# A change to a kernel

A Trainium2 kernel in raw Bass. Each change is traced through the code before it is run; then its result is given, and at the end why.

## The inputs

From the reference program:

~~~python
D_MODEL = 1024
BATCH = 1
SEQ = 1024
DEPTH = 1
CHUNK = 64
Q_BLOCK = 128
MEM_LEN = 256
NORM_EPS = 1e-6
MIX_WIDTH = D_MODEL
MLA_WIDTH = MIX_WIDTH // 2
RWKV_WIDTH = MIX_WIDTH - MLA_WIDTH
MLA_HEADS = 8
MLA_V_DIM = MLA_WIDTH // MLA_HEADS
MLA_NOPE_DIM = MLA_V_DIM
MLA_ROPE_DIM = MLA_NOPE_DIM // 2
MLA_Q_RANK = 3 * D_MODEL // 16
MLA_KV_RANK = D_MODEL // 8
ROPE_THETA = 10000.0
RWKV_HEAD = 64
RWKV_HEADS = RWKV_WIDTH // RWKV_HEAD
DECAY_RANK = 32
ICL_RANK = 32
GATE_RANK = 96
VRES_RANK = 32
GN_EPS = 64e-5
CA_HEADS = 4
CA_HEAD_DIM = D_MODEL // CA_HEADS
D_FF = 4 * D_MODEL
MLA_COLS = MLA_Q_RANK + MLA_KV_RANK + MLA_ROPE_DIM
RWKV_COLS0 = 3 * RWKV_WIDTH + DECAY_RANK + ICL_RANK + GATE_RANK
RWKV_COLS = RWKV_COLS0 + VRES_RANK
IN_COLS0 = MLA_COLS + RWKV_COLS0
IN_COLS = MLA_COLS + RWKV_COLS
kernel_name = "hybrid_mla_rwkv7_stream_encoder"
~~~

The reference program's inputs, by name, type and shape:

~~~text
x: float32 [1, 1024, 1024]
mem: float32 [1, 256, 1024]
positions: int32 [1, 1024]
mix_norm: float32 [1, 1024]
w_in_first: float32 [1024, 2048]
w_in_rest: float32 [0, 1024, 2080]
shift_mu_first: float32 [1696]
shift_mu_rest: float32 [0, 1728]
mla_q_norm: float32 [1, 192]
mla_w_uq: float32 [1, 192, 768]
mla_kv_norm: float32 [1, 128]
mla_w_ukv: float32 [1, 128, 1024]
mla_out_norm: float32 [1, 512]
rwkv_w0: float32 [1, 512]
rwkv_w2: float32 [1, 32, 512]
rwkv_a0: float32 [1, 512]
rwkv_a2: float32 [1, 32, 512]
rwkv_g2: float32 [1, 96, 512]
rwkv_v0: float32 [0, 512]
rwkv_v2: float32 [0, 32, 512]
rwkv_k_k: float32 [1, 512]
rwkv_k_a: float32 [1, 512]
rwkv_r_k: float32 [1, 8, 64]
rwkv_ln_w: float32 [1, 512]
rwkv_ln_b: float32 [1, 512]
w_out: float32 [1, 1024, 1024]
ca_norm: float32 [1, 1024]
mem_norm: float32 [1024]
ca_wq: float32 [1, 1024, 1024]
ca_wkv: float32 [1, 1024, 2048]
ca_wo: float32 [1, 1024, 1024]
mlp_norm: float32 [1, 1024]
mlp_w_up: float32 [1, 1024, 4096]
mlp_w_down: float32 [1, 4096, 1024]
final_norm: float32 [1024]
~~~

## The kernel

This version passes the check below. Parts that the changes do not touch are left out, as marked.

~~~python
from contextlib import ExitStack
import math
import numpy as np
import concourse.bass as bass
from concourse import mybir
F32 = mybir.dt.float32
F32R = mybir.dt.float32r
I32 = mybir.dt.int32
ACT = mybir.ActivationFunctionType
ALU = mybir.AluOpType
AX_X = mybir.AxisListType.X
P = 128
D = 1024
S = 1024
KT = D // P
NW = S // P
HALF = 512
MEM = 256
CH = 64
NC = S // CH
HD = 64
BLK = 16
LEVELS = 2
SUBST = (range(0, 8), range(8, BLK - 1))
PAD = BLK * (P + 1)
MLA_HEADS = 8
PAIRS = 4
CA_HEADS = 4
QR, KVR, ROPE = 192, 128, 32
EPS = 1e-6
GN_EPS = 64e-5
EXPM05 = math.exp(-0.5)
MLA_SCALE = (HD + ROPE) ** -0.5
CA_SCALE = 256 ** -0.5
MAGIC = 12582912.0
T_CQ, T_CQWA, T_CKV, T_GK, T_R, T_K, T_V = 0, 1, 2, 3, 4, 8, 12
V_MIX, V_CA, V_MLP, V_FIN, V_MEM, V_MU = 0, 8, 16, 24, 32, 40
V_QN, V_KVN, V_ON = 56, 58, 59
V_W0, V_A0, V_KK, V_KA, V_RK, V_LW, V_LB = 63, 67, 71, 75, 79, 83, 87
NV = 91
C_ID, C_MS, C_ML, C_BQ, C_SEL, C_E1, C_E2, C_BO, C_BM, C_RA, C_RB = (
    0, 128, 512, 640, 896, 1152, 1280, 1408, 1536, 1664, 1792)
C_GE, C_ONE, C_INV, C_SGN, C_NH, C_PI2 = 1920, 1921, 1922, 1923, 1924, 1940
NCON = 1941
U_IN, U_OUT, U_MK, U_MV, U_Q, U_O, U_MLP = 0, 16, 24, 32, 40, 48, 56
UNITS = U_MLP + 64
FILL = 6
PROJ_TILE = [T_CQ, T_CQWA, T_CKV, T_GK] + [t + p for p in range(PAIRS) for t in (T_R, T_K, T_V)]
MEM_UNITS = U_Q - U_MK
def constants():
    c = np.zeros((P, NCON), np.float32)
    i = np.arange(P)
    part, free = i[:, None], i[None, :]
    same = part // CH == free // CH
    c[:, C_ID:C_ID + P] = np.eye(P)
    for n in range(3):
        c[:, C_MS + P * n:C_MS + P * n + P] = same & ((part < free) if n == 1 else (part <= free))
    c[:, C_ML:C_ML + P] = same & (free < part)
    for n in range(LEVELS):
        m = BLK << n
        c[:, C_BQ + P * n:C_BQ + P * n + P] = (
            (part // (2 * m) == free // (2 * m)) & (part % (2 * m) < m) & (free % (2 * m) >= m))
    for h in range(2):
        c[:, C_SEL + P * h:C_SEL + P * h + P] = (free < HD) & (part == free + HD * h)
    r = np.arange(ROPE)
    half = ROPE // 2
    for base in (64, 96):
        c[96 + r, C_E1 + base + r] = 1.0
        c[96 + half + r[:half], C_E2 + base + r[:half]] = -1.0
        c[96 + r[:half], C_E2 + base + half + r[:half]] = 1.0
    c[:, C_BO:C_BO + P] = same
    c[:, C_BM:C_BM + P] = same / HD
    c[:, C_GE] = GN_EPS
    c[:, C_ONE] = 1.0
    inv = (10000.0 ** (-np.arange(0, ROPE, 2) / ROPE)).astype(np.float32)
    c[:, C_INV] = inv[i % half]
    c[:, C_SGN] = np.where(i % ROPE < half, -1.0, 1.0)
    c[0, C_RA:C_RA + P] = i < CH
    c[0, C_RB:C_RB + P] = np.where(i >= CH, -1e30, 0.0)
    c[:, C_NH:C_NH + 16] = -0.5
    c[:, C_PI2] = math.pi / 2
    return c
BESIDE = 6
SLOTS = 44
POST = 0
RP_SET = 6
SPLITS = ((10, 4), (14, 2))
QUOTA = (13, 13, 11, 10, 8, 8, 6, 6, 5)
def fill_plan():
    plan, left, u, half, owed = {}, 24, FILL, 1, 0
    for h in range(MLA_HEADS):
        for slot in range(len(QUOTA)):
            owed += QUOTA[slot] if h < BESIDE else 0
            n = min(owed, left) if u < U_OUT else 0
            owed -= n
            left -= n
            end = None
            if u < U_OUT and left == 0:
                end = (u, half)
                left, u, half = 24, u + (half == 0), 1 - half
            plan[h, slot] = (n, end)
    return plan, [(u, 1)] * (u < U_OUT and left < 24)
FILLS, UNFILLED = fill_plan()
class Steps:
    def __init__(self, semaphore, names):
        self.sem, self.names, self.n = semaphore, names, len(names)
        self.pos = {name: i + 1 for i, name in enumerate(names)}
        assert len(self.pos) == self.n
        self.next = 0
    def at(self, name, turn=0):
        return (turn + 1) * self.n + self.pos[name]
    def one(self, name):
        assert self.names[self.next % self.n] == name, (self.names[self.next % self.n], name)
        self.next += 1
        return 1
def build(nc, x_t, mem_t, pos, wall, vecs, con_d, headw, wv_d, lora_d, out_t):
    with ExitStack() as ctx:
        def sb(name, shape, dt=F32):
            return ctx.enter_context(nc.sbuf_tensor(name, shape, dt))
        def overlay(*specs):
            made, size = [], 0
            for name, shape, dt in specs:
                with nc.sbuf_tensor(name, shape, dt) as t:
                    made.append(t)
                size = max(size, int(np.prod(shape[1:])))
            sb(specs[0][0] + "_place", [P, size])
            return made
        def sem(name):
            return ctx.enter_context(nc.semaphore(name))
        xn, sa = overlay(("xn", [P, KT, 2, S], F32R), ("sa", [P, 16384], F32))
        proj, hid, sbx, memr = overlay(("proj", [P, 16, S], F32), ("hid", [P, KT, 2, S], F32R),
                                       ("sbx", [P, 16384], F32), ("memr", [P, 16384], F32R))
        H = sb("H", [P, KT, S])
        wraw, sc_w = overlay(("wraw", [P, 2, KT * P], F32), ("sc_w", [P, 2048], F32))
        wsp, sc_s = overlay(("wsp", [P, 2, KT, 2, P], F32R), ("sc_s", [P, 4096], F32))
        con = sb("con", [P, NCON])
        vec = sb("vec", [P, NV])
        omu = sb("omu", [P, 16])
        vech = sb("vech", [P, 12])
        small = sb("small", [P, 64])
        rsm = sb("rsm", [HD, 64])
        step = sb("step", [P, S])
        tmp = sb("tmp", [P, 2, S])
        ssum = sb("ssum", [P, S])
        o_stage = sb("o_stage", [P, S])
        mO_odd = sb("mO_odd", [P, S])
        mst = sb("mst", [P, 80])
        mask_row = sb("mask_row", [1, 2 * P], mybir.dt.bfloat16)
        ident = con[:, C_ID:C_ID + P]
        PS = ctx.enter_context(nc.psum_tensor("PS", [P, 8, HALF], F32))
        def two(b):
            return PS[:, b:b + 2, :].rearrange("p a n -> p (a n)")
        def win(w):
            return slice(P * w, P * w + P)
        hs_ = H[:, :, :].rearrange("p k t -> p (k t)")
        mV = tmp[:, 0, :].rearrange("p (w n) -> p w n", w=NW)
        mO = [t.rearrange("p (w n) -> p w n", w=NW) for t in (hs_[:, 0:1024], mO_odd[:, :])]
        mQ = hs_[:, 1024:2048]
        mK = hs_[:, 2048:3072]
        mP = [hs_[:, 3072:4096], hs_[:, 4096:5120]]
        mPT = [hs_[:, 5120:6144], hs_[:, 6144:7168]]
        mCS = hs_[:, 7168:8192]
        mCos, mSin = mP[1], mPT[0]
        posi = mPT[1].bitcast(I32)
        mT = [tmp[:, 0, :], tmp[:, 1, :]]
        mNeg = [mst[:, 8 * k:8 * k + 8] for k in range(2)]
        mSum = [mst[:, 16 + 16 * k:32 + 16 * k] for k in range(2)]
        mSq, mFac = mst[:, 48:64], mst[:, 64:80]
        headw_sb = ssum[:, 0:640]
        wv_sb = ssum[:, 640:768]
        o_places = [hs_[:, 7168:8192], proj[:, T_K, :], proj[:, T_K + 1, :], o_stage[:, :]]
        o_dram = nc.dram_tensor("o_dram", (PAIRS, P, S), F32, kind="Internal").ap()
        def place(n):
            return sa[:, 1024 * n:1024 * n + 1024]
        def rows4(ap):
            return [ap[:, HALF * k:HALF * k + HALF].rearrange("p (w n) -> p w n", w=4) for k in range(2)]
        rAR = [sa[:, 2048 * n:2048 * n + 2048].rearrange("p (w a t) -> p w a t", w=NW, a=2) for n in range(2)]
        rB, rBh, rKh = ([place(b + n) for n in range(2)] for b in (4, 6, 8))
        rT1, rW, rWi, rA, rKK = (place(n) for n in range(10, 15))
        rStep = step[:, :]
        rBV = [proj[:, t, :] for t in (T_CQ, T_CKV, T_V, T_V + 1)]
        rSq = mO_odd[:, :]
        rWT = [rsm[:, 32 * n:32 * n + 32].rearrange("p (c h) -> p c h", h=2) for n in range(2)]
        rAL = [rows4(hs_[:, 0:1024]) + rows4(place(15)), rows4(hs_[:, 1024:2048]) + rows4(hs_[:, 2048:3072])]
        rXX = [hs_[:, 3072 + 512 * w:3584 + 512 * w].rearrange("p (a h n) -> p a h n", a=2, h=2)
               for w in range(NW)]
        rQ = [sc_w[:, 256 * n:256 * n + 256].rearrange("p (h n) -> p h n", h=2) for n in range(2)]
        rSC = [sc_w[:, 512 + 768 * n:1280 + 768 * n].rearrange("p (h k n) -> p h k n", h=2, k=3) for n in range(2)]
        def wbuf(n, k):
            return sc_s[:, 1280 * n + 256 * k:1280 * n + 256 * k + 256]
        rAG, rBK, rVZ, rPG, rRY = ([wbuf(n, k).rearrange("p (h n) -> p h n", h=2) for n in range(2)]
                                   for k in range(5))
        lora_wa, lora_g = sc_s[:, 2560:2816], sc_s[:, 2816:2944]
        bA, bT, bX, bXT = (sc_s[:, 2944 + 256 * k:3200 + 256 * k].rearrange("p (i n) -> p i n", n=BLK) for k in range(4))
        rDg, rMT = ssum[:, 0:512], ssum[:, 512:1024]
        rST = tmp[:, :, :].rearrange("p a (c h n) -> p (a c) h n", h=2, n=HD)
        zeros = proj[:, T_V + 1:T_V + 4, :].rearrange("p k t -> p (k t)")[:, 0:PAD]
        matrices = [nc.dram_tensor(name, (P, PAD), F32, kind="Internal").ap() for name in ("a_dram", "x_dram", "xt_dram")]
        def window_in_dram(k, w):
            return matrices[k].rearrange("(w h b) n -> w h (b n)", h=2, b=8)[w, :, 0:P * P].rearrange(
                "h (p n) -> p h n", n=P)
        def head_in_dram(k, n):
            return matrices[k].rearrange("(w h b) n -> w h (b n)", h=2, b=8)[
                4 * (n // 2):4 * (n // 2) + 4, n % 2, 0:P * P].rearrange("w (p n) -> p w n", n=P)
        def blocks_in_dram(k):
            return matrices[k][:, 0:BLK * P].rearrange("p (i n) -> p i n", n=P)[:, :, 0:BLK]
        def mixed(t):
            return o_places[t] if t < 4 else proj[:, T_R + t - 4, :]
        cQ = sbx[:, 0:8192].rearrange("p (k t) -> p k t", k=KT)
        cMem = sbx[:, 0:2048].rearrange("p (k t) -> p k t", k=KT)
        cMt = sbx[:, 2048:4096].rearrange("p (k t) -> p k t", k=KT)
        cMs = sbx[:, 16128:16384]
        cK = sbx[:, 8192:10240].rearrange("p (k t) -> p k t", k=KT)
        cV = sbx[:, 10240:12288].rearrange("p (k t) -> p k t", k=2)
        memn = memr[:, 12288:16384].rearrange("p (k a t) -> p k a t", k=KT, a=2)
        cVT = [sbx[:, 4096 + MEM * n:4096 + MEM * n + MEM] for n in range(2)]
        cVh = [sbx[:, 12288 + 512 * n:12800 + 512 * n].rearrange("p (k n) -> p k n", k=2) for n in range(2)]
        cP = [sbx[:, 13312 + 512 * n:13824 + 512 * n].rearrange("p (w n) -> p w n", w=2) for n in range(2)]
        cPT = [sbx[:, 14336 + 1024 * n:15360 + 1024 * n].rearrange("p (k q) -> p k q", k=2) for n in range(2)]
        cQh = [tmp[:, :, :], sa[:, 14336:16384].rearrange("p (k t) -> p k t", k=2)]
        cMax, cBias, cSum, cInv = (small[:, 16 * n:16 * n + 16] for n in range(4))
        con_loaded, vec_loaded = sem("con_loaded"), sem("vec_loaded")
        x_loaded = [sem(f"x_loaded{k}") for k in range(KT)]
        raw_loaded = [sem("raw_loaded0"), sem("raw_loaded1")]
        pos_loaded, wv_loaded, headw_loaded = sem("pos_loaded"), sem("wv_loaded"), sem("headw_loaded")
        lora_loaded, gate_loaded, mem_loaded = sem("lora_loaded"), sem("gate_loaded"), sem("mem_loaded")
        zeros_made, zeros_stored = sem("zeros_made"), sem("zeros_stored")
        a_stored, a_blocks_loaded, x_blocks_stored = sem("a_stored"), sem("a_blocks_loaded"), sem("x_blocks_stored")
        xx_loaded = [sem(f"xx_loaded{g}") for g in range(NW // 2)]
        half_ready, half_free = sem("half_ready"), sem("half_free")
        o_stored, o_loaded = sem("o_stored"), sem("o_loaded")
        mask_made, step_made = sem("mask_made"), sem("step_made")
        stored = sem("stored")
        vec_made = sem("vec_made")
        w_split = sem("w_split")
        w_head = sem("w_head")
        mem_head, mem_split = sem("mem_head"), sem("mem_split")
        acc_ready = sem("acc_ready")
        acc_free = sem("acc_free")
        proj_part = sem("proj_part")
        sq_ready = sem("sq_ready")
        sq_added = sem("sq_added")
        nsum_ready, var_ready, std_ready, rstd_ready, nb_ready = (
            sem("nsum_ready"), sem("var_ready"), sem("std_ready"), sem("rstd_ready"), sem("nb_ready"))
        scaled = sem("scaled")
        head_ready = sem("head_ready")
        xn_ready = sem("xn_ready")
        h_added = sem("h_added")
        ssum_zero = sem("ssum_zero")
        pool_turn = sem("pool_turn")
        relu_ready, hsq_ready, hhead_ready, hid_ready = (
            sem("relu_ready"), sem("hsq_ready"), sem("hhead_ready"), sem("hid_ready"))
        ca_hi, ca_lo = sem("ca_hi"), sem("ca_lo")
        out_scaled = sem("out_scaled")
        MP_ACT = Steps(sem("mla_pre_act"), ["sin", "cos", "sq1", "sq2", "sq3", "std"])
        MP_DVE = Steps(sem("mla_pre_dve"), ["posf", "ang", "turns", "m1", "r1", "m2", "r2", "clamp", "abs",
                                            "one", "csc", "css", "var1", "var", "rstd", "kr1", "kr2", "kr",
                                            "cq0", "cq1", "ckv"])
        MP_PE = Steps(sem("mla_pre_pe"), ["sums", "e12", "bq", "bkv"])
        m_pe, m_act, m_dve, m_pool = ["qp0", "kp0", "vp0"], ["k0", "v0"], ["q0"], []
        for h in range(MLA_HEADS):
            p, last = h // 2 - 1, h == MLA_HEADS - 1
            for q in range(NW):
                m_pe += [f"s{h}_{q}"] + [f"t{h}_{q - 1}"] * (q >= 1) + [f"o{h}_{q - 2}"] * (q >= 2)
                m_act += [f"e{h}_{q}"] + [f"t{h}_{q - 1}"] * (q >= 1)
                m_dve += [f"m{h}_{q}"] + [f"ot{p}_{q - 6}"] * (q >= 6 and h % 2 == 0 and p >= 0) + [f"o{h}_{q - 2}"] * (q >= 2)
                if h % 2 == 0 and p >= 0:
                    m_dve += {1: [f"ss{p}", f"s2{p}", f"vr{p}"], 4: [f"nm{p}"]}.get(q, [])
                    m_pe += [f"mt{p}_{q - 5}"] * (q in (5, 6))
            m_pe += [f"qp{h + 1}"] * (not last) + [f"t{h}_7"] + [f"kp{h + 1}"] * (not last) + [f"o{h}_6", f"o{h}_7"]
            m_pe += [f"vp{h // 2 + 1}"] * (h % 2 == 1 and not last)
            m_act += [f"t{h}_7"] + [f"k{h + 1}"] * (not last) + [f"v{h // 2 + 1}"] * (h % 2 == 1 and not last)
            m_dve += [f"q{h + 1}"] * (not last) + [f"o{h}_6", f"o{h}_7"]
            m_pool += [f"sq{h // 2}", f"pw{h // 2}"] * (h % 2 == 1)
        p = PAIRS - 1
        m_dve += [f"ss{p}", f"s2{p}", f"vr{p}", f"nm{p}", f"ot{p}_0", f"ot{p}_1"]
        m_pe += [f"mt{p}_0", f"mt{p}_1"]
        M_PE, M_ACT, M_DVE, M_POOL = (Steps(sem("mla_pe"), m_pe), Steps(sem("mla_act"), m_act),
                                      Steps(sem("mla_dve"), m_dve), Steps(sem("mla_pool"), m_pool))
        rp_act, rp_dve = sem("rwkv_set_act"), sem("rwkv_set_dve")
        def each(names):
            return [f"{x}_{n}" for n in range(PAIRS) for x in names]
        P_PE = Steps(sem("prep_pe"), each(["lw0", "lw1", "la0", "la1", "ks0", "ks1", "rk0", "rk1",
                                           "al0", "al1", "al2", "al3"]))
        P_ACT = Steps(sem("prep_act"), each(["tw0", "tw1", "ta0", "ta1", "kksq", "kl0", "kl1", "kf", "W", "Wi", "wt0", "wt1", "afirst"]))
        P_DVE = Steps(sem("prep_dve"), each(
            ["kk", "t1p", "L", "na", "nkk", "am", "k2", "kt", "at", "b", "bt", "rk",
             "bv0", "bv1", "al0", "al1", "al2", "al3", "x0", "x1"]
            + [x for j in range(BLK - 1) for x in (f"xm{j}", f"xa{j}")] + ["xt"]))
        P_POOL = Steps(sem("prep_pool"), each(["rt", "kh", "bh"]))
        O_PE = Steps(sem("post_pe"), each(["mean0", "mean1", "vs0", "vs1", "lg0", "lg1"]))
        O_ACT = Steps(sem("post_act"), each(["ysq", "vl0", "vl1", "vf"]))
        O_DVE = Steps(sem("post_dve"), each(["yc0", "yc1", "yn", "yb", "out0", "out1"]))
        l_pe, l_act, l_dve, l_pool = ["sc0_0", "sc0_1", "tok0_0", "tok0_1", "akv0_0", "akv0_1"], [], ["sc0_0", "sc0_1"], []
        l_act += [f"{x}0_{w}" for w in range(2) for x in ("ag", "bk", "vz")] + [f"akv0_{w}" for w in range(2)]
        for p in range(PAIRS):
            for g in range(NW // 2):
                ab = [f"{p}_{2 * g + k}" for k in range(2)]
                more = g < NW // 2 - 1 or p < PAIRS - 1
                nx = [f"{p}_{2 * g + 2 + k}" if g < NW // 2 - 1 else f"{p + 1}_{k}" for k in range(2)]
                for lv in range(LEVELS):
                    for x in ("q", "z"):
                        l_pe += [f"{x}{lv}_{v}" for v in ab]
                        l_dve += [f"{x}{lv}_{v}" for v in ab]
                for x in ("pg", "ry"):
                    l_pe += [f"{x}{v}" for v in ab]
                    l_act += [f"{x}{v}" for v in ab]
                l_pe += [f"mn{v}" for v in ab]
                l_pool += [f"dg{v}" for v in ab]
                l_dve += [f"mt{p}_{g}"]
                for k in range(4):
                    c = 4 * g + k
                    if c < NC - 1:
                        l_pe += [f"st{p}_{c}"]
                        l_dve += [f"st{p}_{c}"]
                    l_pe += [f"y{p}_{c}"]
                    if more:
                        l_pe += [f"sc{nx[k]}" if k < 2 else f"tok{nx[k - 2]}"]
                    if more and k < 2:
                        l_dve += [f"sc{nx[k]}"]
                    if k % 2:
                        l_act += [f"y{ab[k // 2]}"]
                    if more and k >= 2:
                        l_act += [f"{x}{nx[k - 2]}" for x in ("ag", "bk", "vz")]
                if more:
                    l_pe += [f"akv{v}" for v in nx]
                    l_act += [f"akv{v}" for v in nx]
        L_PE, L_ACT, L_DVE, L_POOL = (Steps(sem("loop_pe"), l_pe), Steps(sem("loop_act"), l_act),
                                      Steps(sem("loop_dve"), l_dve), Steps(sem("loop_pool"), l_pool))
        def following(p, g, k):
            return (p, 2 * g + 2 + k) if g < NW // 2 - 1 else (p + 1, k)
        def beside_heads(h, q):
            i = 9 * (h - BESIDE) + q
            return (2 * i + 1, 2 * i + 2) if h >= BESIDE else ()
        vt_copied, vt_turned = sem("vt_copied"), sem("vt_turned")
        mm_act, mm_dve, mm_pe = sem("mem_act"), sem("mem_dve"), sem("mem_pe")
        ca_stage = sem("ca_stage")
        C_PE = Steps(sem("ca_pe"), ["s0"] + [x for g in range(8) for x in
                                             ([f"s{g + 1}"] if g < 7 else []) + [f"t{g}"]
                                             + ([f"o{g // 2 - 1}"] if g in (2, 4, 6) else [])] + ["o3"])
        C_ACT = Steps(sem("ca_act"), [x for g in range(8) for x in
                                      [f"e{g}"] + ([f"h{g // 2 - 1}"] if g in (3, 5, 7) else [])] + ["h3"])
        C_DVE = Steps(sem("ca_dve"), ["m0", "b0"] + [x for g in range(8) for x in
                                                     [f"r{g}", f"p{g}"] + ([f"m{g + 1}", f"b{g + 1}"] if g < 7 else [])
                                                     + ([f"c{g - 1}"] if g else [])
                                                     + ([f"l{g // 2 - 2}"] if g in (4, 6) else [])]
                      + ["c7", "l2", "l3"])
        STEPS = (MP_ACT, MP_DVE, MP_PE, M_PE, M_ACT, M_DVE, M_POOL, P_PE, P_ACT, P_DVE, P_POOL, O_PE, O_ACT, O_DVE,
                 L_PE, L_ACT, L_DVE, L_POOL, C_PE, C_ACT, C_DVE)
        def by_pool(u):
            return u - MEM_UNITS if u >= U_Q else u
        block = ctx.enter_context(nc.Block())
        @block.sync
        def _(sp):
            def weights(u0, n):
                with sp.Fori(0, n // 2) as i:
                    for k in range(2):
                        if U_MK + 2 <= u0 <= U_Q + 1:
                            sp.wait_ge(mem_split, 2 * i + (u0 - U_MK - 1 + k))
                        else:
                            sp.wait_ge(w_split, 2 * i + (by_pool(u0) + k + 1))
                        sp.dma_start(wraw[:, k, :], wall[bass.ds(2 * i + (u0 + k), 1)].rearrange(
                            "a p n -> (a p) n")).then_inc(raw_loaded[k], 16)
            for kt in range(KT):
                sp.dma_start(H[:, kt, :], x_t[kt]).then_inc(x_loaded[kt], 16)
            sp.dma_start(vec[:, :], vecs).then_inc(vec_loaded, 16)
            sp.dma_start(con[:, :], con_d).then_inc(con_loaded, 16)
            weights(U_IN, 4)
            sp.wait_ge(zeros_made, 1)
            for k in (1, 2):
                sp.dma_start(matrices[k], zeros).then_inc(zeros_stored, 16)
            def head_weights(p):
                if p == 0:
                    sp.wait_ge(nsum_ready, 1)
                else:
                    sp.wait_ge(M_PE.sem, M_PE.at(f"kp{2 * p - 1}", -1))
                sp.dma_start(headw_sb, headw[p]).then_inc(headw_loaded, 16)
                sp.dma_start(wv_sb, wv_d[:, P * p:P * p + P]).then_inc(wv_loaded, 16)
            def weight(u):
                sp.wait_ge(w_split, u + 1)
                sp.dma_start(wraw[:, u % 2, :], wall[u]).then_inc(raw_loaded[u % 2], 16)
            def store_o(p):
                sp.wait_ge(M_DVE.sem, M_DVE.at(f"ot{p}_1", -1))
                sp.dma_start(o_dram[p], o_stage[:, :]).then_inc(o_stored, 16)
            head_weights(0)
            sp.wait_ge(xn_ready, KT)
            sp.dma_start(posi, pos.broadcast_to([P, S])).then_inc(pos_loaded, 16)
            for u in range(4, 11):
                weight(u)
            head_weights(1)
            for u in range(11, 15):
                weight(u)
            head_weights(2)
            store_o(0)
            weight(15)
            store_o(1)
            head_weights(3)
            def lora_first(n):
                if n >= 1:
                    sp.wait_ge(P_PE.sem, P_PE.at(f"la1_{n - 1}", -1))
                else:
                    sp.wait_ge(acc_ready, U_OUT + 2)
                sp.dma_start(lora_wa, lora_d[n, :, 0:2 * P]).then_inc(lora_loaded, 16)
            def lora_gate(m):
                if m >= 1:
                    sp.wait_ge(O_PE.sem, O_PE.at(f"lg1_{m - 1}", -1))
                sp.dma_start(lora_g, lora_d[m, :, 2 * P:3 * P]).then_inc(gate_loaded, 16)
            def blocks(n):
                for k in range(4):
                    sp.wait_ge(P_DVE.sem, P_DVE.at(f"al{k}_{n}", -1))
                    sp.dma_start(head_in_dram(0, k), rAL[n % 2][k]).then_inc(a_stored, 16)
                sp.wait_ge(a_stored, 64 * (n + 1))
                sp.dma_start(bA, blocks_in_dram(0)).then_inc(a_blocks_loaded, 16)
            def inverse(n):
                sp.wait_ge(P_DVE.sem, P_DVE.at(f"xt_{n}", -1))
                sp.dma_start(blocks_in_dram(1), bX).then_inc(x_blocks_stored, 16)
                sp.dma_start(blocks_in_dram(2), bXT).then_inc(x_blocks_stored, 16)
                sp.wait_ge(x_blocks_stored, 32 * (n + 1))
                for w in range(NW):
                    if n >= 1:
                        sp.wait_ge(L_PE.sem, L_PE.at(f"pg{n - 1}_{w}", -1))
                    elif w == 0:
                        sp.wait_ge(M_PE.sem, M_PE.at(f"o{MLA_HEADS - 1}_{NW - 1}", -1))
                    for k in range(2):
                        sp.dma_start(rXX[w][:, k], window_in_dram(1 + k, w)).then_inc(xx_loaded[w // 2], 16)
            lora_first(0)
            lora_gate(0)
            store_o(2)
            blocks(0)
            inverse(0)
            sp.wait_ge(o_stored, 16 * (PAIRS - 1))
            for p in range(PAIRS):
                if p < PAIRS - 1:
                    sp.dma_start(o_places[p], o_dram[p]).then_inc(o_loaded, 16)
                if p < PAIRS - 1:
                    lora_first(p + 1)
                if p >= 1:
                    lora_gate(p)
                if p < PAIRS - 1:
                    blocks(p + 1)
                    inverse(p + 1)
            sp.wait_ge(O_DVE.sem, O_DVE.at(f"out1_{PAIRS - 1}", -1))
            sp.dma_start(cMem, mem_t.rearrange("k p t -> p k t")).then_inc(mem_loaded, 16)
            weights(U_OUT, 2)
            sp.wait_ge(xn_ready, KT + PAIRS)
            for kt in range(KT):
                sp.dma_start(H[:, kt, :], x_t[kt]).then_inc(x_loaded[kt], 16)
            weights(U_OUT + 2, U_MK - U_OUT)
            weights(U_MK + 2, MEM_UNITS)
            weights(U_Q + 2, UNITS - U_Q - 2)
            for kt in range(KT):
                sp.wait_ge(out_scaled, kt + 1)
                sp.dma_start(out_t[kt], proj[:, kt, :]).then_inc(stored, 16)
            sp.wait_ge(stored, 16 * KT)
        @block.gpsimd
        def _(pool):
            def split_weights(u0, n):
                with pool.Fori(0, n // 2) as i:
                    for k in range(2):
                        raw = wraw[:, k, :].rearrange("p (k n) -> p k n", k=KT)
                        pool.wait_ge(raw_loaded[k], 16 * (i + (u0 // 2 + 1)))
                        pool.wait_ge(acc_ready, 2 * i + (u0 + k + 1))
                        nc.gpsimd.sem_inc(pool_turn, 1)
                        nc.gpsimd.tensor_copy(wsp[:, k, :, 0, :], raw).then_inc(w_head, 1)
                        pool.wait_ge(w_head, 2 * i + (by_pool(u0) + k + 1))
                        nc.gpsimd.tensor_tensor(wsp[:, k, :, 1, :], raw, wsp[:, k, :, 0, :].bitcast(F32),
                                                ALU.subtract).then_inc(w_split, 1)
            nc.gpsimd.sem_inc(w_split, 2)
            nc.gpsimd.memset(zeros, 0.0).then_inc(zeros_made, 1)
            nc.gpsimd.memset(step[:, :], 1.0).then_inc(step_made, 1)
            pool.wait_ge(step_made, 1)
            nc.gpsimd.memset(step[:, 0:S:CH], 0.0).then_inc(step_made, 1)
            split_weights(U_IN, 10)
            def pair_norm(p):
                pool.wait_ge(M_DVE.sem, M_DVE.at(f"o{2 * p + 1}_7", -1))
                if p >= 1:
                    pool.wait_ge(o_stored, 16 * p)
                o_all = mO[p % 2].rearrange("p w n -> p (w n)")
                nc.gpsimd.tensor_tensor(o_stage[:, :], o_all, o_all, ALU.mult).then_inc(M_POOL.sem, M_POOL.one(f"sq{p}"))
                pool.wait_ge(M_DVE.sem, M_DVE.at(f"vr{p}", -1))
                nc.gpsimd.tensor_tensor(mFac, mSq, con[:, C_NH:C_NH + 16], ALU.pow).then_inc(
                    M_POOL.sem, M_POOL.one(f"pw{p}"))
            def prep(n, s):
                i = n % 2
                wt = rW.rearrange("p (c t) -> p c t", c=NC)[:, :, CH - 1:CH].broadcast_to([P, NC, CH])
                if s == 9:
                    pool.wait_ge(P_ACT.sem, P_ACT.at(f"W_{n}", -1))
                    if n >= 2:
                        pool.wait_ge(L_PE.sem, L_PE.at(f"ry{n - 2}_{NW - 1}", -1))
                    nc.gpsimd.tensor_tensor(rAR[i][:, :, 1, :], proj[:, T_R + n, :].rearrange("p (w t) -> p w t", w=NW),
                                            rW.rearrange("p (w t) -> p w t", w=NW),
                                            ALU.mult).then_inc(P_POOL.sem, P_POOL.one(f"rt_{n}"))
                if s == 13:
                    pool.wait_ge(P_DVE.sem, P_DVE.at(f"kt_{n}", -1))
                    nc.gpsimd.tensor_tensor(rKh[i].rearrange("p (c t) -> p c t", c=NC),
                                            proj[:, T_K + n, :].rearrange("p (c t) -> p c t", c=NC), wt,
                                            ALU.mult).then_inc(P_POOL.sem, P_POOL.one(f"kh_{n}"))
                if s == 16:
                    pool.wait_ge(P_DVE.sem, P_DVE.at(f"bt_{n}", -1))
                    nc.gpsimd.tensor_tensor(rBh[i].rearrange("p (c t) -> p c t", c=NC),
                                            rB[i].rearrange("p (c t) -> p c t", c=NC), wt,
                                            ALU.mult).then_inc(P_POOL.sem, P_POOL.one(f"bh_{n}"))
            for p in range(PAIRS):
                pair_norm(p)
                if p < len(SPLITS):
                    split_weights(*SPLITS[p])
                if p == PAIRS - 2:
                    for s in range(SLOTS):
                        prep(0, s)
            for p in range(PAIRS):
                for g in range(NW // 2):
                    for k in range(2):
                        w, i = 2 * g + k, k
                        if w >= 2:
                            pool.wait_ge(L_DVE.sem, L_DVE.at(f"mt{p}_{w // 2 - 1}", -1))
                        elif p >= 1:
                            pool.wait_ge(L_DVE.sem, L_DVE.at(f"mt{p - 1}_{NW // 2 - 1}", -1))
                        if w == 0:
                            pool.wait_ge(P_ACT.sem, P_ACT.at(f"wt1_{p}", -1))
                            pool.wait_ge(rp_dve, RP_SET)
                        nc.gpsimd.tensor_tensor(
                            rDg[0:HD, 256 * i:256 * i + 256].rearrange("p (c h n) -> p c h n", c=2, h=2),
                            ident[0:HD, 0:HD].rearrange("p (a b n) -> p a b n", a=1, b=1).broadcast_to([HD, 2, 2, HD]),
                            rWT[p % 2][:, 2 * w:2 * w + 2].rearrange("p c (h n) -> p c h n", n=1).broadcast_to(
                                [HD, 2, 2, HD]), ALU.mult).then_inc(L_POOL.sem, L_POOL.one(f"dg{p}_{w}"))
                    for s in range(11 * g, 11 * g + 11):
                        if p < PAIRS - 1:
                            prep(p + 1, s)
            pool.wait_ge(O_PE.sem, O_PE.at(f"lg1_{PAIRS - 1}", -1))
            split_weights(U_OUT, U_MK - U_OUT)
            split_weights(U_Q, U_O - U_Q)
            pool.wait_ge(acc_free, U_Q + 4)
            pool.wait_ge(xn_ready, 3 * KT)
            with pool.Fori(0, CA_HEADS // 2) as i:
                for a in range(2):
                    if a == 1:
                        pool.wait_ge(acc_free, U_O + 2)
                    pool.wait_ge(C_PE.sem, C_PE.at(f"o{2 * a + 1}", i - 1))
                    nc.gpsimd.sem_inc(pool_turn, 1)
                    for k in range(2):
                        nc.gpsimd.tensor_copy(cQh[a][:, k, :], cQ[:, bass.ds(4 * i + (2 * a + k), 1), :].rearrange(
                            "p a t -> p (a t)")).then_inc(ca_stage, 1)
                    for k in range(2):
                        nc.gpsimd.tensor_copy(cVh[a][:, k, :], cV[:, k, bass.ds(512 * i + 256 * a, 256)]).then_inc(
                            ca_stage, 1)
            split_weights(U_O, UNITS - U_O)
        @block.tensor
        def _(pe):
            nc.tensor.sem_inc(acc_ready, 2)
            nc.tensor.sem_inc(C_PE.sem, C_PE.n)
            def gemm(u0, n, src, ready):
                with pe.Fori(0, n // 2) as i:
                    for k in range(2):
                        unit(2 * i + (u0 + k), k, src, ready, u0 >= U_Q)
            def unit(u, k, src, ready, after_memory=True):
                pe.wait_ge(w_split, u + (3 - MEM_UNITS if after_memory else 3))
                pe.wait_ge(acc_free, u + 1)
                for kt in range(KT):
                    ready(kt)
                    for a, b in ((0, 0), (0, 1), (1, 0)):
                        for half in range(2):
                            last = nc.tensor.matmul(
                                PS[:, 2 * k + half, :], wsp[:, k, kt, a, :],
                                src[:, kt, b, HALF * half:HALF * half + HALF],
                                start=(kt == 0 and (a, b) == (0, 0)), stop=(kt == KT - 1 and a == 1))
                last.then_inc(acc_ready, 1)
            def norm(n):
                pe.wait_ge(sq_added, KT * (n + 1))
                for w in range(NW):
                    last = nc.tensor.matmul(PS[:, 4, w:w + 1], ssum[:, win(w)], con[:, C_ONE:C_ONE + 1],
                                            start=True, stop=True)
                last.then_inc(nsum_ready, 1)
                pe.wait_ge(rstd_ready, n + 1)
                for w in range(NW):
                    last = nc.tensor.matmul(PS[:, 5 + w // 4, P * (w % 4):P * (w % 4) + P],
                                            small[:, 16 + w:17 + w].broadcast_to([P, P]), ident,
                                            start=True, stop=True)
                last.then_inc(nb_ready, 1)
            def split_ready(n):
                return lambda kt: pe.wait_ge(xn_ready, KT * n + kt + 1)
            pe.wait_ge(con_loaded, 16)
            norm(0)
            gemm(U_IN, 4, xn, split_ready(0))
            def g_half(u, half, bank):
                pe.wait_ge(w_split, u + 3)
                if u < FILL and half == 1 and u > 4:
                    pe.wait_ge(half_free, u - 4)
                elif half == 1:
                    pe.wait_ge(acc_free, u + 2)
                elif u < FILL:
                    pe.wait_ge(acc_free, u + 2)
                else:
                    pe.wait_ge(half_free, u - 3)
                for kt in range(KT):
                    for a, b in ((0, 0), (0, 1), (1, 0)):
                        last = nc.tensor.matmul(PS[:, bank, :], wsp[:, u % 2, kt, a, :],
                                                xn[:, kt, b, HALF * half:HALF * half + HALF],
                                                start=(kt == 0 and (a, b) == (0, 0)), stop=(kt == KT - 1 and a == 1))
                        if kt == KT - 1 and a == 1:
                            last.then_inc(acc_ready if half == 0 else half_ready, 1)
                        yield
            def g_fill():
                for u in range(FILL, U_OUT):
                    for half in (1, 0):
                        yield from g_half(u, half, 7)
            def whole(g):
                for _ in g:
                    pass
            pe.wait_ge(MP_ACT.sem, MP_ACT.at("sq3", -1))
            for w in range(NW):
                nc.tensor.matmul(PS[:, 4, w:w + 1], mQ[:, win(w)], con[:, C_ONE:C_ONE + 1], start=True, stop=False)
                nc.tensor.matmul(PS[:, 4, w:w + 1], mK[0:HD, win(w)], con[0:HD, C_ONE:C_ONE + 1], start=False, stop=True)
            for w in range(NW):
                last = nc.tensor.matmul(PS[:, 4, NW + w:NW + w + 1], mP[0][:, win(w)], con[:, C_ONE:C_ONE + 1],
                                        start=True, stop=True)
            last.then_inc(MP_PE.sem, MP_PE.one("sums"))
            whole(g_half(4, 1, 6))
            pe.wait_ge(acc_free, 4 + 2)
            for half in range(2):
                hs = slice(HALF * half, HALF * half + HALF)
                nc.tensor.matmul(PS[:, half, :], con[96:P, C_E1:C_E1 + P], proj[96:P, T_GK, hs], start=True, stop=True)
                last = nc.tensor.matmul(PS[:, 2 + half, :], con[96:P, C_E2:C_E2 + P], proj[96:P, T_GK, hs],
                                        start=True, stop=True)
            last.then_inc(MP_PE.sem, MP_PE.one("e12"))
            pe.wait_ge(MP_DVE.sem, MP_DVE.at("rstd", -1))
            for w in range(NW):
                last = nc.tensor.matmul(PS[:, 4 + w // 4, P * (w % 4):P * (w % 4) + P],
                                        small[:, 32 + w:33 + w].broadcast_to([P, P]), ident, start=True, stop=True)
            last.then_inc(MP_PE.sem, MP_PE.one("bq"))
            whole(g_half(4, 0, 7))
            pe.wait_ge(MP_DVE.sem, MP_DVE.at("kr2", -1))
            for w in range(NW):
                last = nc.tensor.matmul(PS[:, w // 4, P * (w % 4):P * (w % 4) + P],
                                        small[:, 40 + w:41 + w].broadcast_to([P, P]), ident, start=True, stop=True)
            last.then_inc(MP_PE.sem, MP_PE.one("bkv"))
            whole(g_half(5, 1, 6))
            whole(g_half(5, 0, 7))
            def halves(k):
                return slice(HALF * k, HALF * k + HALF)
            def m_at(st, name):
                pe.wait_ge(st.sem, st.at(name, -1))
            def query_proj(h):
# ... lines 643 to 655 left out
            def key_proj(h):
                if h >= 1:
                    m_at(M_ACT, f"e{h - 1}_7")
                wq = 320 * (h % 2) + 2 * P
                for half in range(2):
                    last = nc.tensor.matmul(PS[0:HD, 2 + half, :], headw_sb[:, wq:wq + HD], proj[:, T_CKV, halves(half)],
                                            start=True, stop=True)
                last.then_inc(M_PE.sem, M_PE.one(f"kp{h}"))
            def value_proj(p):
                pe.wait_ge(wv_loaded, 16 * (p + 1))
                if p >= 1:
                    m_at(M_ACT, f"t{2 * p - 1}_7")
                for w in range(NW):
                    last = nc.tensor.matmul(PS[:, 4 + w // 4, P * (w % 4):P * (w % 4) + P], proj[:, T_CKV, win(w)], wv_sb,
                                            start=True, stop=True)
                last.then_inc(M_PE.sem, M_PE.one(f"vp{p}"))
# ... lines 672 to 717 left out
            def filler(h, slot):
                for _ in range(FILLS[h, slot][0]):
                    next(fill)
            def r_at(st, name):
                pe.wait_ge(st.sem, st.at(name, -1))
            def low_rank(weights, rows, t, bank, half):
                return nc.tensor.matmul(PS[:, bank, :], weights, proj[rows, t, halves(half)], start=True, stop=True)
            def block_sums(half, mask, src, bank):
                return nc.tensor.matmul(PS[:, bank, :], con[:, mask:mask + P], src[:, halves(half)], start=True, stop=True)
            def prep(n, s):
                i, wa, sem_ = n % 2, slice(64, P), P_PE.sem
                def one(name):
                    return P_PE.one(f"{name}_{n}")
# ... lines 731 to 775 left out
                def one(name):
                    return O_PE.one(f"{name}_{m}")
# ... lines 778 to 827 left out
            def a_v(p, w):
                s = w % 2
                r_at(L_ACT, f"vz{p}_{w}")
                for h in range(2):
                    last = nc.tensor.matmul(PS[:, s, HD * h:HD * h + HD], rSC[s][:, h, 1, :], rVZ[s][:, h, HD:P],
                                            start=True, stop=True)
                last.then_inc(L_PE.sem, L_PE.one(f"akv{p}_{w}"))
# ... lines 835 to 863 left out
            def solve(p, w):
                s = w % 2
                r_at(L_ACT, f"akv{p}_{w}")
                r_at(L_DVE, f"z{LEVELS - 1}_{p}_{w}")
                for h in range(2):
                    last = nc.tensor.matmul(PS[:, 2 + 2 * s, win(h)], rXX[w][:, 1, h, :], rAG[s][:, h, :],
                                            start=True, stop=True)
                last.then_inc(L_PE.sem, L_PE.one(f"pg{p}_{w}"))
# ... lines 872 to 914 left out
            def beside(p, s):
                if p >= 1:
                    post(p - 1, s - POST)
                else:
                    attention_end(s)
                if p < PAIRS - 1:
                    prep(p + 1, s)
# ... lines 922 to 950 left out
            def attention_end(s):
                if s in (6, 7):
                    turn_o(PAIRS - 1, s - 6)
# ... lines 954 to 1006 left out
            def turn_values(u):
                pe.wait_ge(vt_copied, u + 1)
                for t in range(2):
                    last = nc.tensor.transpose(PS[:, 2 * (u % 2) + 1, win(t)], cVT[u % 2][:, win(t)], ident)
                last.then_inc(vt_turned, 1)
# ... lines 1012 to 1069 left out
            def ca_ready(kt):
                pe.wait_ge(C_DVE.sem, C_DVE.at("l3", 1))
# ... lines 1072 to 1083 left out
        def _(act):
            nc.scalar.sem_inc(C_ACT.sem, C_ACT.n)
            def square(i, src):
                nc.scalar.activation(tmp[:, i % 2, :], src, ACT.Square).then_inc(sq_ready, 1)
            def norm(n):
                act.wait_ge(var_ready, n + 1)
                nc.scalar.activation(small[:, 8:16], small[:, 0:8], ACT.Sqrt).then_inc(std_ready, 1)
            def heads(n):
                for kt in range(KT):
                    act.wait_ge(scaled, KT * n + kt + 1)
                    nc.scalar.copy(xn[:, kt, 0, :], tmp[:, kt % 2, :]).then_inc(head_ready, 1)
# ... lines 1095 to 1118 left out
            def m_at(st, name):
                act.wait_ge(st.sem, st.at(name, -1))
            def keys(h):
                m_at(M_PE, f"kp{h}")
                nc.scalar.copy(mK[0:HD], two(2)[0:HD]).then_inc(M_ACT.sem, M_ACT.one(f"k{h}"))
            def values(p):
                m_at(M_PE, f"vp{p}")
                nc.scalar.copy(mV.rearrange("p w n -> p (w n)"), two(4)).then_inc(M_ACT.sem, M_ACT.one(f"v{p}"))
# ... lines 1127 to 1136 left out
            def turned(h, q):
                m_at(M_PE, f"t{h}_{q}")
                if q >= 2:
                    m_at(M_PE, f"o{h}_{q - 2}")
                elif h >= 1:
                    m_at(M_PE, f"o{h - 1}_{q + 6}")
                nc.scalar.copy(mPT[q % 2][:, 0:P * (q + 1)], two(4)[:, 0:P * (q + 1)]).then_inc(
                    M_ACT.sem, M_ACT.one(f"t{h}_{q}"))
            half_e = 0.5 * EXPM05
            def halves(k):
                return slice(HALF * k, HALF * k + HALF)
            def r_at(st, name):
                act.wait_ge(st.sem, st.at(name, -1))
            def prep(n, s):
                i, sem_ = n % 2, P_ACT.sem
                def one(name):
                    return P_ACT.one(f"{name}_{n}")
# ... lines 1154 to 1217 left out
            def a_v(p, w):
                s = w % 2
                r_at(L_PE, f"akv{p}_{w}")
                nc.scalar.copy(rAG[s][:, :, HD:P], PS[:, s, 0:P].rearrange("p (h n) -> p h n", h=2)).then_inc(
                    L_ACT.sem, L_ACT.one(f"akv{p}_{w}"))
            def beside(p, s):
                if p >= 1:
                    post(p - 1, s - POST)
                if p < PAIRS - 1:
                    prep(p + 1, s)
# ... lines 1228 to 1286 left out
            def residual_squares(u0, n):
                with act.Fori(0, 4) as i:
                    for k in range(2):
                        act.wait_ge(h_added, 2 * i + (u0 + k + 1))
                        act.wait_ge(sq_added, 2 * i + (KT * n + k - 1))
                        square(k, H[:, bass.ds(2 * i + k, 1), :].rearrange("p a t -> p (a t)"))
# ... lines 1293 to 1297 left out
            def value_columns(u):
                act.wait_ge(acc_ready, U_MV + u + 3)
                nc.scalar.copy(cVT[u % 2], PS[:, 2 * (u % 2), 0:MEM]).then_inc(vt_copied, 1)
            def value_rows(u):
                act.wait_ge(vt_turned, u + 1)
                nc.scalar.copy(cV[:, :, win(u)], PS[:, 2 * (u % 2) + 1, 0:MEM].rearrange(
                    "p (t n) -> p t n", t=2)).then_inc(acc_free, 1)
# ... lines 1305 to 1331 left out
                def cheads(o):
                    act.wait_ge(C_PE.sem, C_PE.at(f"o{o}", i))
                    half = HALF * (o % 2)
                    nc.scalar.copy(xn[:, bass.ds(4 * i + 2 * (o // 2), 2), 0, half:half + HALF],
                                   PS[:, 2 * (o % 2):2 * (o % 2) + 2, :]).then_inc(C_ACT.sem, C_ACT.one(f"h{o}"))
# ... lines 1337 to 1368 left out
        def _(dve):
# ... lines 1370 to 1372 left out
            def norm(n):
                dve.wait_ge(nsum_ready, n + 1)
                nc.vector.tensor_scalar(small[:, 0:8], PS[:, 4, 0:NW], 1.0 / D, EPS, ALU.mult, ALU.add).then_inc(
                    var_ready, 1)
                dve.wait_ge(std_ready, n + 1)
                nc.vector.reciprocal(small[:, 16:24], small[:, 8:16]).then_inc(rstd_ready, 1)
            def scale_and_split(n, pas, gain, between=lambda kt: None):
                def rest(kt):
                    dve.wait_ge(head_ready, KT * pas + kt + 1)
                    nc.vector.tensor_tensor(xn[:, kt, 1, :], tmp[:, kt % 2, :], xn[:, kt, 0, :].bitcast(F32),
                                            ALU.subtract).then_inc(xn_ready, 1)
# ... lines 1384 to 1407 left out
            def mp(ins, name):
                ins.then_inc(MP_DVE.sem, MP_DVE.one(name))
            def after(name):
                dve.wait_ge(MP_DVE.sem, MP_DVE.at(name, -1))
# ... lines 1412 to 1433 left out
            def first_unit(u):
                evict(u, 0, S, two(2 * (u % 2)), acc_ready, u + 3, acc_free, u + 1)
# ... lines 1436 to 1486 left out
            def m(ins, name):
                ins.then_inc(M_DVE.sem, M_DVE.one(name))
            def m_at(st, name):
                dve.wait_ge(st.sem, st.at(name, -1))
            def queries(h):
                m_at(M_PE, f"qp{h}")
                m(nc.vector.tensor_tensor(mQ, two(0), mCS, ALU.mult), f"q{h}")
            def row_max(h, q):
                m_at(M_PE, f"s{h}_{q}")
                if h >= 2:
                    m_at(M_ACT, f"e{h - 2}_{q}")
                m(nc.vector.tensor_reduce(mNeg[h % 2][:, q:q + 1], two(2 * (q % 2))[:, 0:P * (q + 1)], AX_X, ALU.max,
                                          negate=True), f"m{h}_{q}")
            def keep_o(h, q):
                m_at(M_PE, f"o{h}_{q}")
                if q == 0 and h % 2 == 0 and h >= 4:
                    m_at(M_PE, f"mt{h // 2 - 2}_1")
                m(nc.vector.tensor_copy(mO[h // 2 % 2][:, q, HD * (h % 2):HD * (h % 2) + HD],
                                        PS[:, 6, 0:HD]), f"o{h}_{q}")
            def pair_sums(p):
                m_at(M_POOL, f"sq{p}")
                m(nc.vector.tensor_reduce(mSq, o_stage[:, :].rearrange("p (a n) -> p a n", n=HD), AX_X, ALU.add), f"ss{p}")
                m_at(M_ACT, f"e{2 * p + 1}_{NW - 1}")
                m(nc.vector.tensor_tensor(mFac, mSum[p % 2], mSum[p % 2], ALU.mult), f"s2{p}")
                m_at(M_DVE, f"s2{p}")
                m(nc.vector.scalar_tensor_tensor(mSq, mFac, HD * EPS, mSq, ALU.mult, ALU.add), f"vr{p}")
            def pair_scale(p):
                m_at(M_POOL, f"pw{p}")
                o_all = mO[p % 2].rearrange("p w (h n) -> p (w h) n", n=HD)
                m(nc.vector.tensor_tensor(o_all, o_all, mFac.rearrange("p (a n) -> p a n", n=1).broadcast_to(
                    [P, 16, HD]), ALU.mult), f"nm{p}")
            def o_out(p, half):
                m_at(M_PE, f"mt{p}_{half}")
                m(nc.vector.tensor_scalar(o_stage[:, HALF * half:HALF * half + HALF], PS[:, 6, :],
                                          vec[:, V_ON + p:V_ON + p + 1], HD ** 0.5, ALU.mult, ALU.mult), f"ot{p}_{half}")
            def filled(h, slot):
                end = FILLS[h, slot][1]
                if end is not None:
                    evict_half(*end)
            def r_at(st, name):
                dve.wait_ge(st.sem, st.at(name, -1))
            def halves(k):
                return slice(HALF * k, HALF * k + HALF)
# ... lines 1530 to 1532 left out
                def r(ins, name):
                    ins.then_inc(P_DVE.sem, P_DVE.one(f"{name}_{n}"))
                def own(name):
                    r_at(P_DVE, f"{name}_{n}")
# ... lines 1537 to 1621 left out
                def r(ins, name):
                    ins.then_inc(O_DVE.sem, O_DVE.one(f"{name}_{m}"))
                def own(name):
                    r_at(O_DVE, f"{name}_{m}")
# ... lines 1626 to 1642 left out
            def masked_scores(p, w):
                s = w % 2
                r_at(L_PE, f"sc{p}_{w}")
                for h in range(2):
                    ins = nc.vector.tensor_tensor(rSC[s][:, h].rearrange("p k n -> p (k n)"), PS[:, h, 0:3 * P],
                                                  con[:, C_MS:C_MS + 3 * P], ALU.mult)
                ins.then_inc(L_DVE.sem, L_DVE.one(f"sc{p}_{w}"))
            def beside(p, s):
                if p >= 1:
                    post(p - 1, s - POST)
                else:
                    attention_end(s)
                if p < PAIRS - 1:
                    prep(p + 1, s)
# ... lines 1657 to 1687 left out
            def attention_end(s):
                if s == 1:
                    pair_sums(PAIRS - 1)
                if s == 5:
                    pair_scale(PAIRS - 1)
                if s in (6, 7):
                    o_out(PAIRS - 1, s - 6)
# ... lines 1695 to 1792 left out
            def value_weights(kt):
                raw = wraw[:, kt % 2, :].rearrange("p (k n) -> p k n", k=KT)
                dve.wait_ge(mem_head, 8 + kt + 1)
                nc.vector.tensor_tensor(wsp[:, kt % 2, :, 1, :], raw, wsp[:, kt % 2, :, 0, :].bitcast(F32),
                                        ALU.subtract).then_inc(mem_split, 1)
# ... lines 1798 to 1800 left out
                def c(ins, name):
                    ins.then_inc(C_DVE.sem, C_DVE.one(name))
                def own(name):
                    dve.wait_ge(C_DVE.sem, C_DVE.at(name, i))
                def crow_max(g):
                    cols = slice(2 * g, 2 * g + 2)
                    dve.wait_ge(C_PE.sem, C_PE.at(f"s{g}", i))
                    c(nc.vector.tensor_reduce(cMax[:, cols], PS[:, 4 + g % 2, :].rearrange("p (w n) -> p w n", w=2),
                                              AX_X, ALU.max), f"m{g}")
                    own(f"m{g}")
                    c(nc.vector.tensor_scalar(cBias[:, cols], cMax[:, cols], -CA_SCALE, None, ALU.mult), f"b{g}")
                def normalise(g):
                    cols = slice(2 * g, 2 * g + 2)
                    dve.wait_ge(C_ACT.sem, C_ACT.at(f"e{g}", i))
                    c(nc.vector.reciprocal(cInv[:, cols], cSum[:, cols]), f"r{g}")
                    own(f"r{g}")
                    c(nc.vector.tensor_tensor(cP[g % 2], cP[g % 2], cInv[:, cols].rearrange(
                        "p (w n) -> p w n", n=1).broadcast_to([P, 2, MEM]), ALU.mult), f"p{g}")
                def copy_cpt(g):
                    dve.wait_ge(C_PE.sem, C_PE.at(f"t{g}", i))
                    j = g % 4
                    c(nc.vector.tensor_copy(cPT[j // 2][:, :, 256 * (j % 2):256 * (j % 2) + 256],
                                            PS[:, 6 + g % 2, :].rearrange("p (k n) -> p k n", k=2)), f"c{g}")
                def crest(o):
                    dve.wait_ge(C_ACT.sem, C_ACT.at(f"h{o}", i))
                    half = HALF * (o % 2)
                    dst = xn[:, bass.ds(4 * i + 2 * (o // 2), 2), :, half:half + HALF]
                    c(nc.vector.tensor_tensor(dst[:, :, 1, :], PS[:, 2 * (o % 2):2 * (o % 2) + 2, :],
                                              dst[:, :, 0, :].bitcast(F32), ALU.subtract), f"l{o}")
# ... lines 1830 to 1875 left out
def tiles(w, rows):
    k, n = w.shape
    return w.reshape(k // P, P, n // P, P).transpose(2, 1, 0, 3).reshape(n // P, P, k)
# ... lines 1879 to 1899 left out
    def put(col, v):
        v = np.asarray(v).reshape(-1, P).T
        vecs[:, col:col + v.shape[1]] = v
# ... lines 1903 to 1928 left out
def kernel(**inputs):
# ... lines 1930 to 1933 left out
    for name, a in layout(**inputs).items():
        a = np.ascontiguousarray(a)
        arrays[f"in_{name}_dram"] = a
        args.append(nc.dram_tensor(f"in_{name}_dram", a.shape, mybir.dt.from_np(a.dtype), kind="ExternalInput").ap())
    args.append(nc.dram_tensor("out_0_dram", (KT, P, S), F32, kind="ExternalOutput").ap())
# ... lines 1939 to 1942 left out
~~~

## The check

Each version is built for the chip and then run in the instruction-level simulator with its race detector on. The run must end, and the outputs must be finite and agree with the reference within bounds. A version can fail by a data race, a semaphore race, a deadlock, NaN or inf, wrong values, a read of memory that it has not written, or a refusal by the build. The simulator fills memory that was never written with NaN and refuses most reads of bytes that still belong to an earlier tile.

## Change 1, to the kernel above

~~~diff
--- before.py
+++ after.py
@@ -82,7 +82,7 @@
     return c
 BESIDE = 6
 SLOTS = 44
-POST = 0
+POST = 22
 RP_SET = 6
 SPLITS = ((10, 4), (14, 2))
 QUOTA = (13, 13, 11, 10, 8, 8, 6, 6, 5)
@@ -434,11 +434,11 @@
                     sp.dma_start(o_places[p], o_dram[p]).then_inc(o_loaded, 16)
                 if p < PAIRS - 1:
                     lora_first(p + 1)
-                if p >= 1:
-                    lora_gate(p)
                 if p < PAIRS - 1:
                     blocks(p + 1)
                     inverse(p + 1)
+                if p >= 1:
+                    lora_gate(p)
             sp.wait_ge(O_DVE.sem, O_DVE.at(f"out1_{PAIRS - 1}", -1))
             sp.dma_start(cMem, mem_t.rearrange("k p t -> p k t")).then_inc(mem_loaded, 16)
             weights(U_OUT, 2)
~~~

### Trace

1. The diff.
   - Hunk 1: `POST` goes from 0 to 22. Its visible uses are `post(p - 1, s - POST)` in the `beside` functions of the tensor, scalar and vector engines. It touches the O_PE, O_ACT and O_DVE counters, `lora_g`, the post buffers and the post PSUM bank.
   - Hunk 2: in the sync engine's loop over `p`, `lora_gate(p)` moves behind `blocks(p + 1)` and `inverse(p + 1)`. It touches `lora_g` (`sc_s[:, 2816:2944]`), `gate_loaded`, and the order of the sync queue.

2. Slot range. The pool runs `for s in range(11 * g, 11 * g + 11)` for g = 0..3, so s covers 0..43, matching `SLOTS = 44`. Post slots therefore become -22..21: at s=0 the call is post(p-1, -22), at s=22 slot 0, at s=43 slot 21. Does post have work past slot 21? The bodies of `post` are left out, as is the tail that runs post for pair 3. Post has 6 PE names, 4 scalar names and 6 vector names per pair, which 22 slots can plausibly hold. Dropped work would make a later `one` assertion fail at build. This stays open; nothing printed shows an overflow.

3. Order of counters. Post uses the O_ semaphores and prep the P_ ones, with separate `Steps`. Shifting one against the other leaves each list's own order as it was, so `one` asserts the same sequences.

4. Sync queue, first trips. At p=0: load o_places[0], `lora_first(1)`, `blocks(1)`, `inverse(1)`; no gate load. At p=1: load o_places[1], `lora_first(2)` after la1_1, `blocks(2)`, `inverse(2)` up to `pg1_7`, then `lora_gate(1)` waiting for `lg1_0`. That step is now in loop 1 at slot 22 or later. Could the sync engine hold up loop 1? `blocks(2)` and `inverse(2)` no longer stand behind `lg1_0`, so the vector engine's wait for block loads in prep(2) does not depend on post(0)'s `lg1_0`. Under the old queue order, late post would have risked that cycle; the move removes it.

5. Gate arrival. post(1) runs in loop 2 from slot 22 and needs gate 1. Its load needs `pg1_7` and `lg1_0`, both in loop 1's PE program, before loop 2. Middle trip p=2: gate 2 waits for `lg1_1` (loop 2) and `pg2_7`, and serves post(2) in loop 3. Last, p=3: no blocks; `lora_gate(3)` waits for `lg1_2` in loop 3 and serves the post after the loop. `lora_first(p+1)` for prep in loop p waits behind gate p-1, whose `lg1_{p-2}` lies in loop p-1. Every edge goes back, so no cycle appears.

6. Overwrite of `lora_g`. `O_PE.at(f"lg1_{m - 1}", -1)` still precedes each reload, and the increment follows the previous reader. The single buffer is safe. `inverse` and `blocks` do not write `sc_s[:, 2816:2944]`; bA begins at 2944.

7. Do o loads lose an order? `o_places[1]` is proj T_K, loaded at p=1 after `inverse(1)` waited for `pg0_7`; no gate load preceded it before either. `o_places[2]` at p=2 still follows both `inverse(2)` and gate 1. These closed on the printed waits.

8. Could late post meet prep in SBUF? Bonus values sit in `rBV`, one place per pair: T_CQ, T_CKV, T_V, T_V+1, so prep(p+1) writes another place than post(p-1) reads. `rSq` is `mO_odd`, which still holds pair 3's attention output while prep(0) runs beside heads 6 and 7; prep can hardly use it, which leaves it to post. Full sharing is not visible.

9. PSUM. Could post and prep share a bank in a slot-dependent order? `o_out` reads `PS[:, 6, :]` in loop 0, where no post runs; prep(0) runs beside heads whose output uses bank 6 (`PS[:, 6, 0:HD]`), pointing prep at bank 7 and post at bank 6. Printed loop matmuls use low banks (0, 1, 2, 4). The Trainium skill says two engines on one bank and quadrant collide, so a shared bank would matter, but the bodies are left out and the printed lines point to separation.

10. Tail. The pool waits for `lg1_3` before splitting into `wsp`, over `sc_s`; the sync engine waits for `out1_3` before `cMem`. Both name final post steps and hold at any offset.

11. Weighing. The riskiest change is the late read of `lora_g` against its reload, closed by the `lg1_{m-1}` wait; the deadlock risk is closed by the moved gate load. Unseen post slots and banks are the residue. The forecast is a pass.

Verdict before the run: it passes the check (chance of passing: 79 in 100).

### Result

The version passed the check. It also gave the right result on a Trainium2 chip.

## Why change 1 passed

A near version deadlocked:

~~~text
DeadlockException: Deadlock detected!
simulate(): machine quiescent with 37 timeline(s) still parked — deadlock:
  core 0 I-214: parked on SemWait { wait: SyncWait { sync_type: semaphore, id: 175, ant_name: Some("post_pe"), wait_mode: sem_ge_imm, wait_value: Some(6), wait_reg: None }, receive_overhead_ns: 0 }
  core 0 I-3845: parked on SemWait { wait: SyncWait { sync_type: semaphore, id: 180, ant_name: Some("loop_dve"), wait_mode: sem_ge_imm, wait_value: Some(101), wait_reg: None }, receive_overhead_ns: 29 }
[cut]
~~~

From that version to this one:

~~~diff
--- before.py
+++ after.py
@@ -435,9 +435,9 @@
                 if p < PAIRS - 1:
                     lora_first(p + 1)
-                if p >= 1:
-                    lora_gate(p)
                 if p < PAIRS - 1:
                     blocks(p + 1)
                     inverse(p + 1)
+                if p >= 1:
+                    lora_gate(p)
             sp.wait_ge(O_DVE.sem, O_DVE.at(f"out1_{PAIRS - 1}", -1))
             sp.dma_start(cMem, mem_t.rearrange("k p t -> p k t")).then_inc(mem_loaded, 16)
~~~

The easiest break is in the sync engine's in-order program. With `POST = 22`, `post(0)` starts at slot 22 of loop 1, while `lora_gate(p)` at p=1 waits for `lg1_0`. In this version `blocks(2)` and `inverse(2)` are issued before that wait, so `prep(2)` can go on, and the PE can reach `lg1_0`. The gate load still precedes `post(1)` in loop 2, and its wait still protects `lora_g`.

The near version has `lora_gate(p)` first. Its message parks I-214 on `post_pe` at 6. `at("lg1_0", -1)` is 0 plus position 6, and the one printed wait for that value is `lora_gate(1)`'s, with `blocks(2)` queued behind it. The second parked wait is `loop_dve` at 101. Counting `l_dve`: 2 + 59 for pair 0, then 15 + 15 for g=0 and 1 of pair 1, 9 for g=2, so 101 is `st1_8`. That is g=2, whose slots start at 22.

Likely the vector engine's `prep(2)` was waiting there for the block load that I-214 held back; its own parked line is cut, and its body is left out. The rule comes from the code and the message: a wait blocks everything later in its engine's program.

The trace in hindsight. The forecast was right. Step 4 decided it: the moved gate load frees `blocks(2)` and `inverse(2)` from `lg1_0`, and the near version's deadlock, which this move alone removes, bears out the cycle it named; the vector engine's link in it stays inferred. Step 5 recounts correctly.

Step 7 is false in "no gate load preceded it before either": `lora_gate(0)` stands before the loop in both orders; `lora_gate(1)` is absent there. The closure survives.

Step 2's slot room, step 8's use of `rBV` and `rSq`, and step 9's banks 6 and 7 rested on left-out bodies of `post` and `prep` or on guesses. The pass settles those doubts for the simulator, and the chip gave the right result too.

To carry over. When work on compute engines is delayed to a later slot, find every wait on its counter in a DMA-issuing engine's program, and check that nothing queued behind that wait is needed before the delayed work can run.
